# A change to a kernel

A Trainium2 kernel in raw Bass. Each change is traced through the code before it is run; then its result is given, and at the end why.

## The inputs

From the reference program:

~~~python
D_MODEL = 1024
BATCH = 1
SEQ = 1024
DEPTH = 1
CHUNK = 64
Q_BLOCK = 128
EPS = 1e-6
POOL_WIDTH = D_MODEL // 4
POOL_WINDOWS = (2, 4, 8, 16)
POOL_GROUPS = len(POOL_WINDOWS)
POOL_GROUP = POOL_WIDTH // POOL_GROUPS
GLA_WIDTH = D_MODEL // 4
GLA_HEADS = 4
GLA_HEAD_DIM = GLA_WIDTH // GLA_HEADS
GLA_GATE_RANK = 16
GLA_TAU = 16.0
FOX_WIDTH = D_MODEL - POOL_WIDTH - GLA_WIDTH
FOX_HEAD_DIM = 64
FOX_HEADS = FOX_WIDTH // FOX_HEAD_DIM
D_FF = ((-(-8 * D_MODEL // 3)) + 255) // 256 * 256
IN_SIZES = (POOL_WIDTH,
            GLA_WIDTH, GLA_WIDTH, GLA_WIDTH, GLA_WIDTH,
            GLA_GATE_RANK,
            FOX_WIDTH, FOX_WIDTH, FOX_WIDTH,
            FOX_HEADS)
IN_WIDTH = sum(IN_SIZES)
CTX_LEN = 256
GRID_W = 64
N_MIXERS = 3
N_ATTN = (DEPTH + 2) // N_MIXERS
N_FNET = (DEPTH + 1) // N_MIXERS
N_RWKV = DEPTH // N_MIXERS
NORM_EPS = 1e-6
DA_HEADS = 8
DA_HEAD_DIM = D_MODEL // DA_HEADS // 2
ROPE_BASE = 10000.0
SUBLN_EPS = 1e-5
FN_GROUPS = 8
def setup_inputs(seed=0):
    out = dict(first_inputs(seed))
    for name, value in second_inputs(seed + 1).items():
        if name != "x":
            out[name + "_2"] = value
    return out
def setup_inputs(seed=0):
    import zlib
    import numpy as np
    out = dict(_drawn_inputs(seed))
    spreads = {}
    factors = {'ln1': 3.414,
     'b_a': 3.943,
     'gla_gn': 8.0,
     'ln2': 4.226,
     'ln_f': 2.736,
     'ctx_2': 4.021,
     'c_ctx_2': 2.996,
     'norm_gain_2': 8.0,
     'ada_b_2': 3.912,
     'final_gain_2': 7.858,
     'da_lam_q_2': 8.0,
     'da_lam_k_2': 8.0,
     'da_subln_gain_2': 22.206}
    for name, (base, spread) in spreads.items():
        noise = np.random.default_rng([zlib.crc32(name.encode()), seed]).standard_normal(out[name].shape)
        drawn = base * np.exp(spread * noise) if base else spread * noise
        out[name] = jnp.asarray(drawn.astype(out[name].dtype))
    for name, factor in factors.items():
        out[name] = (out[name] * factor).astype(out[name].dtype)
    return out
~~~

## The kernel

This version passes the check below. Parts that the changes do not touch are left out, as marked.

~~~python
import math
from collections import namedtuple
from contextlib import ExitStack
import numpy as np
import concourse.bass as bass
from concourse import mybir
F32 = mybir.dt.float32
F32R = mybir.dt.float32r
U32 = mybir.dt.uint32
ACT = mybir.ActivationFunctionType
ALU = mybir.AluOpType
AX = mybir.AxisListType
P = 128
D = 1024
KT = D // P
# ... lines 16 to 48 left out
class Core:
    def __init__(self, nc, ctx, dram):
# ... lines 51 to 60 left out
        self.ident = self.sb("ident", [P, P], F32)
# ... lines 62 to 65 left out
        self.psum = ctx.enter_context(nc.psum_tensor("psum", [P, 8 * 512], F32))
        self.ps = [self.psum[:, i * 512:(i + 1) * 512] for i in range(8)]
# ... lines 68 to 76 left out
class Phase:
    def __init__(self, core, name):
        self.core, self.name, self.stack = core, name, ExitStack()
# ... lines 80 to 84 left out
    def sb(self, name, shape, dt):
        return self.stack.enter_context(self.core.nc.sbuf_tensor(f"{self.name}_{name}", shape, dt))
    def sem(self, name):
        return self.core.sem(f"{self.name}_{name}")
class Weights:
    def __init__(self, ph, core, bufs, last, pieces, raws=2):
# ... lines 91 to 93 left out
        self.core, self.bufs, self.last, self.pieces = core, bufs, last, pieces
# ... lines 95 to 117 left out
        before = [x for x in range(c) if self.bufs[x] == b]
# ... lines 119 to 189 left out
class Transposes:
    def __init__(self, ph, core, y, hi, lo, groups, width, gain, bias=None, first_bank=0, slots=None, tmp=None):
        self.core, self.y, self.hi_t, self.lo_t = core, y, hi, lo
        self.groups, self.width, self.gain, self.bias = groups, width, gain, bias
        self.bank, self.slots = (lambda n: core.ps[first_bank + n % 4]), slots or groups * width
# ... lines 195 to 200 left out
    def pe(self, pe, g, ks=range(KT)):
        if 0 in ks:
            pe.wait_ge(self.ready, g + 1)
        for k in ks:
# ... lines 205 to 207 left out
            for t in range(self.width):
                last = pe.transpose(self.bank(n)[:, t * P:(t + 1) * P],
                                    self.y[:, (g * self.width + t) % self.slots, k * P:(k + 1) * P], self.core.ident[:, :])
            last.then_inc(self.turned, 1)
    def act(self, act, g):
        w = self.width * P
        for k in range(KT):
            n = g * KT + k
            act.wait_ge(self.turned, n + 1)
            act.activation(self.hi_t[:, k, g * w:(g + 1) * w], self.bank(n)[:, 0:w], ACT.Identity,
                           scale=self.gain(k), bias=self.bias(k) if self.bias else 0.0).then_inc(self.hi, 1)
    def dve(self, dve, g):
        w = self.width * P
        for k in range(KT):
            n = g * KT + k
            dve.wait_ge(self.hi, n + 1)
            src, hi, lo = self.bank(n)[:, 0:w], self.hi_t[:, k, g * w:(g + 1) * w], self.lo_t[:, k, g * w:(g + 1) * w]
# ... lines 225 to 234 left out
class MixerWeights:
# ... lines 236 to 238 left out
        self.core = core
# ... lines 240 to 245 left out
    def pair(self, i, c, first=False):
        b, use = ((0, i * 2 + 4), (1, i + 5), (0, i * 2 + 5))[c]
# ... lines 248 to 257 left out
        b, use, free = tile
# ... lines 259 to 261 left out
    def round_hi(self, act, tile):
        b, use, _ = tile
        act.wait_ge(self.loaded[b], use * 16 + 16)
        act.activation(self.core.wh[:, b, :], self.core.wraw[:, b, :], ACT.Copy).then_inc(self.hi[b], 1)
    def subtract_lo(self, pool, tile):
        b, use, _ = tile
# ... lines 268 to 270 left out
    def wait_tile(self, pe, tile):
        b, use, _ = tile
# ... lines 273 to 282 left out
def mixers(core, mix, mix_at, gates):
    nc, d, ps = core.nc, core.d, core.ps
    PAIRS, UNITS = 4, 16
    SLOTS, PIECE_BANK, O_BANK, FIRST_BANKS = 32, 7, 6, (6, 7)
# ... lines 287 to 294 left out
    with Phase(core, "fox") as ph, Phase(core, "gla") as pg, Phase(core, "gate") as pa, Phase(core, "in") as pi:
# ... lines 296 to 364 left out
        s_u, s_pool, s_pooled, s_pm = (pa.sem(n) for n in ("u_copied", "pool_step", "pooled", "pool_mm"))
# ... lines 366 to 371 left out
        s = {n: ph.sem(n) for n in names.split()}
# ... lines 373 to 387 left out
        with nc.Block() as block:
            @block.sync
            def _(sync):
# ... lines 391 to 419 left out
            def _(pool):
# ... lines 421 to 427 left out
                def lag_sum(c, n):
                    lag, q = ((1, 0), (2, 64))[n] if c == 0 else ((1, 0), (2, 0), (4, 0), (8, 64))[n]
                    src, dst = u[:, c, :] if n == 0 else pool_bufs[(n - 1) % 2], pool_bufs[n % 2]
                    if n == 0:
                        pool.wait_ge(s_u, 2 * c + 2)
# ... lines 433 to 471 left out
                pool.dma_start(core.ident[:, :], d["shape_consts"][:, K_ID:K_ID + P]).then_inc(s_first, 16)
# ... lines 473 to 490 left out
            def _(act):
# ... lines 492 to 560 left out
                def stage(n, p, bank=PIECE_BANK):
                    act.wait_ge(ws.piece_done, ws.done(n, p))
                    act.activation(st[:, p // 2, half(p)], ps[bank][:, :], ACT.Copy).then_inc(s["staged"], 1)
# ... lines 564 to 570 left out
                def v_hi(n, j):
                    act.wait_ge(s["v_turned"], 2 * n + j + 1)
                    act.activation(v[0][:, 4 * j:4 * j + 4, :], ps[PIECE_BANK][:, :].rearrange("p (t m) -> p t m", t=4),
# ... lines 574 to 593 left out
                def pool_copy(m):
                    act.wait_ge(ws.piece_done, ws.pool_done(m))
                    act.activation(u[:, m // 2, half(m)], ps[PIECE_BANK][:, :], ACT.Copy).then_inc(s_u, 1)
                def pool_scale(m):
                    c = m // 2
                    act.wait_ge(s_pm, m + 1)
                    act.activation(mix[:, c, half(m)], ps[PIECE_BANK][:, :], ACT.Copy,
                                   scale=core.cols[:, C_POOL + c:C_POOL + c + 1]).then_inc(s_u, 1)
# ... lines 602 to 654 left out
                act.activation(idr[:, :], core.ident[:, :], ACT.Copy)
# ... lines 656 to 712 left out
            def _(dve):
# ... lines 714 to 753 left out
                def states(pr):
# ... lines 755 to 757 left out
                    for n in range(NCH - 1):
                        if n % 8 == 0:
                            dve.wait_ge(s_kv, 4 * pr + n // 4 + 2)
                        bank, c0 = ps[2 * (n // 8) + n % 2], n % 8 // 2 * P
                        for h in range(2):
                            r = slice(h * DH, (h + 1) * DH)
                            last = dve.scalar_tensor_tensor(
                                state[r, n + 1, r], state[r, n, r], dec[r, n:n + 1],
                                bank[r, c0 + h * DH:c0 + (h + 1) * DH], ALU.mult, ALU.add)
# ... lines 767 to 808 left out
                def v_lo(n, j):
                    dve.wait_ge(s["v_hi"], 2 * n + j + 1)
                    dve.tensor_tensor(v[1][:, 4 * j:4 * j + 4, :], ps[PIECE_BANK][:, :].rearrange("p (t m) -> p t m", t=4),
# ... lines 812 to 933 left out
            def _(pe):
# ... lines 935 to 957 left out
                def turn_k_and_v(pr):
# ... lines 959 to 963 left out
                    for n in range(4):
# ... lines 965 to 969 left out
                        for t in range(4):
                            at = ((n % 2) * 4 + t) * P
                            last = pe.transpose(ps[n][:, t * P:(t + 1) * P], src[:, at:at + P], core.ident[:, :])
# ... lines 973 to 997 left out
                    for t in range(4 * hf, 4 * hf + 4):
                        out = ps[4 + hf][:, (t % 4) * P:(t % 4 + 1) * P]
                        for c in range(2):
                            ch = 2 * t + c
                            pe.matmul(out[:, c * CHUNK:(c + 1) * CHUNK], state[:, ch, :],
                                      qx[:, ch * CHUNK:(ch + 1) * CHUNK], start=(c == 0), stop=False)
                        for h in range(2):
                            r = slice(h * DH, (h + 1) * DH)
                            last = pe.matmul(out[r, :], vt[:, t, r], att[:, h, t, :], start=False, stop=True)
                    last.then_inc(s_om, 1)
                def sums_of_squares(pr):
                    for n in range(2):
                        pe.wait_ge(s_oev, 4 * pr + 2 * n + 2)
                        pe.matmul(ps[4 + n][:, :], blk[:, :], sq[:, half(n)], start=True, stop=True).then_inc(s_sm, 1)
                def contract(n, p, k):
                    if k == 0:
                        if p % 2 == 0:
                            ws.wait_tile(pe, ws.pair(n, p // 2))
                        if p:
                            pe.wait_ge(s["staged"], 6 * n + p)
                        else:
                            pe.wait_ge(s["v_done"], 2 * n)
                    ws.contract(pe, ws.pair(n, p // 2), ps[PIECE_BANK][:, :], (p % 2) * HALF, k)
                def contract_pool(m, k):
                    if k == 0:
                        if m % 2 == 0:
                            ws.wait_tile(pe, ws.pool(m // 2))
                        if m:
                            pe.wait_ge(s_u, m)
                        else:
                            pe.wait_ge(s["v_done"], 2 * PAIRS)
                    ws.contract(pe, ws.pool(m // 2), ps[PIECE_BANK][:, :], (m % 2) * HALF, k)
                def mix_pool(m):
                    pe.wait_ge(s_pooled, m // 2 + 1)
                    pe.wait_ge(s_u, 4 + m)
                    pe.matmul(ps[PIECE_BANK][:, :], wp[:, m // 2, :], u[:, m // 2, half(m)], start=True, stop=True)\
                      .then_inc(s_pm, 1)
                def turn_v(n, j):
                    if j == 0:
                        pe.wait_ge(s["staged"], 6 * n + 6)
                    else:
                        pe.wait_ge(s["v_done"], 2 * n + 1)
                    for t in range(4):
                        at = (4 * j + t) * P
                        last = pe.transpose(ps[PIECE_BANK][:, t * P:(t + 1) * P], st[:, 2, at:at + P], core.ident[:, :])
                    last.then_inc(s["v_turned"], 1)
                def score(i, h, qb):
                    pe.wait_ge(s["probs"], i * UNITS + h * 8 + qb + 1)
                    if qb == 0:
                        pe.wait_ge(s["pt_lo"], nth_pt(i, h, 0, 0) + 1)
                        pe.wait_ge(s["f_rows"], 2 * i + h + 1)
                    c0 = slice(qb * P, (qb + 1) * P)
                    keys = (qb + 1) * P
                    for a in range(0, keys, HALF):
                        n = min(HALF, keys - a)
                        at = 1024 * (qb % 2) + a
                        out = core.psum[:, at:at + n]
                        qk.multiply(pe, out, h, c0, slice(a, a + n), stop=(a + n < keys))
                    pe.matmul(core.psum[:, at + n - P:at + n], idr[:, :], ngr[:, :], start=False, stop=True)\
                      .then_inc(s["scored"], 1)
                def turn(i, h, g, kt):
                    n = nth_pt(i, h, g, kt)
                    if kt == 0:
                        pe.wait_ge(s["scaled"], i * UNITS + h * 8 + 4 * g + 6)
                    if third_of(g, kt):
                        pe.wait_ge(s["probs"], i * UNITS + h * 8 + 9)
                    pe.wait_ge(s["pt_lo"], n + 3 - back(g, kt))
                    for b in range(max(kt - 4 * g, 0), 4):
                        last = pe.transpose(turn_bank(g, kt)[:, b * P:(b + 1) * P],
                                            block_of(4 * g + b)[:, kt * P:(kt + 1) * P], core.ident[:, :])
                    last.then_inc(s["pt_turned"], 1)
                def times_v(i, h, g, kt):
                    n = nth_pt(i, h, g, kt)
                    c0 = max(kt - 4 * g, 0) * P
                    if kt == 0:
                        pe.wait_ge(s["o_read"], i * 4 + h * 2 + g + 1)
                    pe.wait_ge(s["pt_lo"], n + 3)
                    out = ps[O_BANK][:, c0:HALF]
                    hi, lo = turned_hi(g, kt)[:, c0:HALF], turned_lo(g, kt)[:, c0:HALF]
                    pe.matmul(out, v[0][:, kt, :], hi, start=(kt == 0), stop=False)
# ... lines 1078 to 1083 stand in the diff
                    pe.wait_ge(s["k_copied"], 2 * i + 2)
                    for slot in range(SLOTS):
                        h, j = slot // 16, slot % 16
                        if slot == 16:
# ... lines 1088 to 1093 stand in the diff
                            for p, k in units[slot][:FIRST_IN_SLOT[j]]:
                                contract(i + 1, p, k)
                        if 4 < j <= 8:
                            times_v(i, h, 0, j - 5)
                        if not more:
                            for m, k in pool_units.get(slot, ()):
                                contract_pool(m, k)
                        if 4 <= j < 8:
                            turn(i, h, 0, j - 4)
                        if j >= 8:
                            for kt in second_turns[j]:
                                turn(i, h, 1, kt)
                        if j > 8:
                            times_v(i, h, 1, j - 9)
                        if more:
                            for p, k in units[slot][FIRST_IN_SLOT.get(j, 0):]:
                                contract(i + 1, p, k)
                            if slot == 29:
                                turn_v(i + 1, 0)
                        elif slot in POOL_MIX:
                            mix_pool(POOL_MIX.index(slot))
                    times_v(i, 1, 1, 7)
                    if more:
                        turn_v(i + 1, 1)
                pe.wait_ge(s_first, 48)
                for g in range(2):
                    tr.pe(pe, g)
                project(0, 20)
                low_rank()
                project(20, 82)
                turn_k_and_v(0)
                project(82, 88)
                attend(0)
                project(88, 93)
                keys_times_values(0)
                project(93, 103)
                outputs(0, 0)
                project(103, 110)
                outputs(0, 1)
                project(110, 117)
                sums_of_squares(0)
                project(117, 138)
                turn_k_and_v(1)
                project(138, 143)
                attend(1)
                project(143, 148)
                keys_times_values(1)
                project(148, 158)
                outputs(1, 0)
                project(158, 166)
                outputs(1, 1)
                project(166, 173)
                sums_of_squares(1)
                project(173, 192)
                turn_v(0, 0)
                turn_v(0, 1)
                pe.wait_ge(s["consts_r"], 1)
                pe.wait_ge(s_rs, 6)
                pairs(pe, body)
class RowProjection:
    EARLY, ORDER, LATE, ON_DVE = (2, 3), (4, 5, 6, 0, 1, 7, 2, 3), (4, 5, 6, 0, 1, 7), (4, 6)
    ON_POOL = (5, 0, 1, 7, 2, 3)
    def __init__(self, ph, core, feat, w_src, raw, wh, wl):
        self.core, self.feat, self.w_src, self.raw, self.wh, self.wl = core, feat, w_src, raw, wh, wl
        self.loaded = [ph.sem(f"row_loaded{k}") for k in range(KT)]
        self.fhi, self.flo, self.whi, self.wlo, self.wlo_dve = (
            ph.sem(n) for n in ("feat_hi", "feat_lo", "row_hi", "row_lo", "row_lo_dve"))
        self.early, self.mm, self.read = ph.sem("early_mm"), ph.sem("tile_mm"), ph.sem("tile_read")
    def sync(self, sync):
        for k in self.ORDER:
            sync.dma_start(self.raw[:, k, :], self.w_src[k, :, :]).then_inc(self.loaded[k], 16)
    def act(self, act):
        def features(n):
            for k in self.LATE[3 * n:3 * n + 3]:
                act.activation(self.core.hh[:, k, :], self.feat[:, k, :], ACT.Copy).then_inc(self.fhi, 1)
        features(0)
        for n, k in enumerate(self.ORDER):
            act.wait_ge(self.loaded[k], 16)
            act.activation(self.wh[:, k, :], self.raw[:, k, :], ACT.Copy).then_inc(self.whi, 1)
            if n == 0:
# ... lines 1174 to 1230 left out
class ModulatedTurn:
    ON_ACT = (1, 3, 6)
    def __init__(self, ph, core, rows, hi, lo, tmp, gain, bias):
        self.core, self.rows, self.hi_t, self.lo_t, self.tmp, self.gain, self.bias = core, rows, hi, lo, tmp, gain, bias
        self.ready, self.turned, self.hi, self.lo, self.whole_act, self.whole_dve = (
            ph.sem(n) for n in ("t_ready", "t_turned", "t_hi", "t_lo", "t_whole_act", "t_whole_dve"))
    def bank(self, n):
        return self.core.ps[n % 4][:, :]
    def pe(self, pe, g, k):
# ... lines 1240 to 1244 left out
        for t in range(4):
            last = pe.transpose(self.bank(n)[:, t * P:(t + 1) * P], self.rows[:, t, k * P:(k + 1) * P], self.core.ident[:, :])
        last.then_inc(self.turned, 1)
    def act(self, act, g, k):
        n = g * KT + k
        act.wait_ge(self.turned, n + 1)
        act.activation(self.hi_t[:, k, g * HALF:(g + 1) * HALF], self.bank(n), ACT.Identity,
                       scale=self.gain(k), bias=self.bias(k)).then_inc(self.hi, 1)
        if k in self.ON_ACT:
            if n >= 2:
                act.wait_ge(self.lo, n - 1)
            act.activation(self.tmp[:, n % 2, :], self.bank(n), ACT.Identity, scale=self.gain(k), bias=self.bias(k))\
               .then_inc(self.whole_act, 1)
    def dve(self, dve, g, k):
# ... lines 1259 to 1262 left out
        else:
# ... lines 1264 to 1266 left out
            dve.tensor_scalar(self.tmp[:, n % 2, :], self.bank(n), self.gain(k), self.bias(k), ALU.mult, ALU.add)\
# ... lines 1268 to 1272 left out
SecondHalf = namedtuple("SecondHalf", "sync pool act dve pe turn add scaled squares means roots inverse normalised whole "
                        "s_t s_add s_ss s_x s_x3 s_st3 s_hc s_gate_st mm wlo ahi alo raw_at hc x3_row row_loaded s_x1")
def second_half(core, ph, pg, pd, mix, mix_at, hid, hid_at):
    nc, d, ps = core.nc, core.d, core.ps
# ... lines 1277 to 1325 left out
    s_row, s_add, s_ss2, s_ms2, s_rt2, s_rec, s_mean = (
# ... lines 1327 to 1335 left out
    nothing = lambda _: None
    def rounds(eng, g, body, stages=()):
        first = len(stages) if g else 1
# ... lines 1339 to 1345 left out
    def sync_program(sync):
# ... lines 1347 to 1388 left out
        for g in range(2):
# ... lines 1390 to 1398 left out
            def store_gate(_):
# ... lines 1400 to 1402 left out
            def load_x1(_):
# ... lines 1404 to 1407 left out
            def store_x3(_):
# ... lines 1409 to 1454 left out
    def squares(act, t, j):
        act.wait_ge(s_t if j else s_add, t + 1)
# ... lines 1457 to 1530 left out
    def add(dve, t):
# ... lines 1532 to 1534 left out
        dve.tensor_tensor(rows(t), core.psum[:, (t % 4) * 1024:(t % 4 + 1) * 1024], rows(t), ALU.add).then_inc(s_add, 1)
# ... lines 1536 to 1672 left out
    def pe_program(pe):
        ws.start_pieces(pe)
        op.pe_first(pe)
        first, second = range(0, 4), range(4, KT)
# ... lines 1677 to 1713 left out
        for k in range(KT):
            for t in range(2):
                last = pe.transpose(ctx_bank(k)[:, t * P:(t + 1) * P], ctx[:, t, k * P:(k + 1) * P], core.ident[:, :])
# ... lines 1717 to 1729 left out
        for g in range(2):
            def body(i, first, last):
                if g and last:
                    for t in range(4):
                        if t == 3:
                            pe.wait_ge(s_add, 6)
# ... lines 1736 to 1744 left out
                for b in range(2):
# ... lines 1746 to 1748 left out
                    for t in (0, 2, 3, 1) if first and b == 0 and g == 0 else range(4):
                        if g == 0 and first and b == 0 and t < 2:
                            pe.wait_ge(s_prod if t else s_silu, 2 * FT + 2)
                        if g and first and b == 0:
                            pe.wait_ge(s_add, t + 1)
# ... lines 1754 to 1756 left out
    return SecondHalf(sync_program, pool_program, act_program, dve_program, pe_program, turn, add, scaled, squares, means,
                      roots, inverse, normalised, whole, s_t, s_add, s_ss2, s_x, s_x3, s_st3, s_hc, s_gate_st, mm, wlo, ahi, alo,
# ... lines 1759 to 1785 left out
class HeadWeights:
    BUF = {"q": 0, "k": 1, "z": 0, "v": 1}
    SOURCE = {"q": 0, "k": 1, "v": 2, "z": 3}
    PIECES, FIRST = 10, 3
    def __init__(self, ph, core):
        self.core = core
# ... lines 1792 to 1828 left out
def differential_attention(core, ph, mix_at, lead):
    nc, d, ps, hc = core.nc, core.d, core.ps, lead.hc
# ... lines 1831 to 1836 left out
    TURN_BANK, O_BANK, SS_BANK, VT_BANK = (7, 6, 5), (0, 3), (4, 7), (4, 2, 6)
    TURNS = len(TURN_BANK)
    VT = ((0, 4), (4, 4), (8, 2))
    def spread(units, slots):
        share, spent, out = sum(u[2] for u in units) / slots, 0.0, [[] for _ in range(slots)]
# ... lines 1842 to 1847 left out
    chunks += [[] for _ in range(STEPS - SHARING)]
    end = [max(n for n in range(STEPS) if (p, KT - 1) in chunks[n]) for p in range(5)]
    z_and_v = spread([(p, k, 0.5 if p == 7 else 0.75 if p == 5 else 1.0) for p in range(5, 10) for k in range(KT)], 16)
    z_alone = spread([(p, k, 1.0) for p in range(5, 7) for k in range(KT)], 10) + [[] for _ in range(6)]
# ... lines 1852 to 1854 left out
    if True:
# ... lines 1856 to 1873 left out
        first_hi, first_lo = ({c: place(f"first_{c}_{n}", [P, D], 16 + 8 * m + 4 * j, F32R) for m, c in enumerate("kz")}
# ... lines 1875 to 1897 left out
        OUT_BANKS = ((1, 1), (0, 4), (5, 1), (3, 4))
# ... lines 1899 to 1901 left out
        so = {n: ph.sem(f"out_{n}") for n in ("w_hi_act w_hi_dve w_lo feat_hi feat_lo_pool feat_lo_dve mm read summed squares "
                                              "means roots inverse y_ready stored row gain").split()}
        ACT_ROWS, POOL_FEATURES = 4, 4
        s_first_loaded, s_first_hi, s_first_lo = ({c: ph.sem(f"first_{c}_{n}") for c in "kz"} for n in ("loaded", "hi", "lo"))
        FIRST = {"q0": ("q", 0, 4), "v0": ("v", 0, 5), "k0": ("k", 0, 6), "vc": ("v", CONTEXT, 7), "kc": ("k", CONTEXT, 4),
                 "k1": ("k", 1, 5), "v1": ("v", 1, 0), "q1": ("q", 1, 7)}
        first_done = {name: n + 1 for n, name in enumerate(FIRST)}
        ROTATED, SPLIT = ("q0", "k0", "k1", "q1"), ("q0", "k0", "kc", "k1", "q1")
        FIRST_VT_BANK = (6, 2, 6)
        FIRST_ROPE = {"q0": 16, "k0": 16, "k1": 32, "q1": 32}
        def first_bank(name):
            c, part, bank = FIRST[name]
            if part != CONTEXT:
                return ps[bank][:, :]
            return ps[bank][:, 0:CTX]
        names = ("rope cos_term shuffled sin_term rotated qk_hi qk_done v_copied z_copied z_done v_turned v_hi v_done "
                 "score0 score1 max0 max1 prob0 prob1 rsum nl comb scaled pt_turned pt_hi pt_lo pv_done o_copied ss_done ln "
                 "rstd o_step o_ready o_stored")
        s = {n: ph.sem(n) for n in names.split()}
# ... lines 1921 to 1932 left out
        with nc.Block() as block:
            @block.sync
            def _(sync):
# ... lines 1936 to 2029 left out
            def _(pool):
# ... lines 2031 to 2095 left out
            def _(act):
# ... lines 2097 to 2153 left out
                def z_copy(h, j):
                    act.wait_ge(ws.piece_done, ws.done(h, 5 + j))
                    act.wait_ge(s["o_ready"], 2 * h + j + 1)
                    act.activation(zs[:, j * HALF:(j + 1) * HALF], ps[BANK[5 + j]][:, :], ACT.Copy).then_inc(s["z_copied"], 1)
                def silu_z(h, j):
                    o = slice(j * HALF, (j + 1) * HALF)
                    act.wait_ge(s["z_copied"], 2 * h + j + 1)
# ... lines 2161 to 2247 left out
                def first_split(name):
                    c, part, _ = FIRST[name]
# ... lines 2250 to 2293 left out
                first_split("q0")
# ... lines 2295 to 2321 left out
            def _(dve):
# ... lines 2323 to 2450 left out
                def first_rest(name):
                    c, part, _ = FIRST[name]
# ... lines 2453 to 2479 left out
                first_terms("q0")
# ... lines 2481 to 2486 left out
                first_rest("q0")
# ... lines 2488 to 2503 left out
                def scaled_sum(n, t, o, banks):
                    dve.wait_ge(so["mm"], n + 1)
                    width = (o.stop - o.start) // len(banks)
                    for j, bank in enumerate(banks):
                        c = slice(o.start + j * width, o.start + (j + 1) * width)
                        last = dve.tensor_tensor(y[:, t, c], bank, gt[:, c], ALU.mult)
# ... lines 2510 to 2513 left out
                def out_banks(t):
                    bank, step = OUT_BANKS[t % 4]
                    if step == 1:
                        return [core.psum[:, bank * HALF:(bank + 2) * HALF]]
                    return [ps[bank][:, :], ps[bank + step][:, :]]
# ... lines 2519 to 2548 left out
            def _(pe):
# ... lines 2550 to 2555 left out
                        if early:
                            pe.wait_ge(s_first_lo[c], 1)
                        if p == 0 or TILE[p - 1] != c:
                            ws.wait_tile(pe, h, c)
                        if p < 2:
                            pe.wait_ge(s["prob0"], h * 8 + 1)
                        elif p < 5:
                            pe.wait_ge(s["shuffled"], 4 * h + p - 1)
                        elif p == 5:
                            pe.wait_ge(s["v_done"], 3 * h + 3)
                        else:
                            pe.wait_ge(s["ln"], 2 * h + 1)
                            pe.wait_ge(s["shuffled"], 4 * h + 4)
                    hi, lo = (hc[0], hc[1]) if ctx else (core.hh, core.hl)
                    n, at = (CTX, 0) if ctx else (HALF, FROM[p] * HALF)
                    ws.contract(pe, c, ps[BANK[p]][:, 0:n], hi, lo, at, n, k, (first_hi[c], first_lo[c]) if early else None)
                def contract_v(h, j, k):
                    ctx = V_FROM[j] == CONTEXT
                    if k == 0:
                        if j == 0:
                            ws.wait_tile(pe, h, "v")
                        if j == 2:
                            pe.wait_ge(s["v_copied"], 3 * h + 1)
                        else:
                            pe.wait_ge(s["z_copied"], 2 * h + j - 1)
                    hi, lo = (hc[0], hc[1]) if ctx else (core.hh, core.hl)
                    n, at = (CTX, 0) if ctx else (HALF, V_FROM[j] * HALF)
                    ws.contract(pe, "v", ps[V_BANK[j]][:, 0:n], hi, lo, at, n, k)
                def turn_v(h, j, banks=VT_BANK):
                    at, n = VT[j]
                    pe.wait_ge(s["v_copied"], 3 * h + 3)
                    for t in range(n):
                        last = pe.transpose(ps[banks[j]][:, t * P:(t + 1) * P], vT[:, (at + t) * P:(at + t + 1) * P],
                                            core.ident[:, :])
                    last.then_inc(s["v_turned"], 1)
                def score(h, qb, z, early):
                    pe.wait_ge(s[f"prob{z}"], h * 8 + qb + 1)
                    if qb == 0 and z == 0:
                        pe.wait_ge(s["qk_done"], 10 * h + (8 if early else 10))
                        pe.wait_ge(s["v_done"], 3 * h + 2)
                    if early and qb == 4 and z == 0:
                        pe.wait_ge(s["qk_done"], 10)
                    if qb == 0 and z == 1:
                        pe.wait_ge(s["o_copied"], 4 * h + 1)
                    for a in range(0, NKEY, HALF):
                        n = min(HALF, NKEY - a)
                        out = core.psum[:, 1536 * z + a:1536 * z + a + n]
                        last = qk.multiply(pe, out, z, slice(qb * P, (qb + 1) * P), slice(a, a + n))
                    last.then_inc(s[f"score{z}"], 1)
                def turn(h, n, more):
                    g, kt = n // NKT, n % NKT
                    if kt == 0:
                        pe.wait_ge(s["scaled"], h * 8 + 4 * g + 6)
                    if n == 0 and more:
                        pe.wait_ge(s["v_copied"], 3 * h + 6)
                    elif n == 0:
                        pe.wait_ge(s["z_copied"], 2 * h + 2)
                    if n == 2:
                        pe.wait_ge(s["prob1"], h * 8 + 9)
                    pe.wait_ge(s["pt_lo"], STEPS * h + n + 1)
                    for b in range(4):
                        last = pe.transpose(ps[TURN_BANK[n % TURNS]][:, b * P:(b + 1) * P],
                                            pr[:, 4 * g + b, kt * P:(kt + 1) * P], core.ident[:, :])
                    last.then_inc(s["pt_turned"], 1)
                def times_v(h, n):
                    g, kt = n // NKT, n % NKT
                    if kt == 0:
                        pe.wait_ge(s[f"prob{g}"], h * 8 + 9)
                    pe.wait_ge(s["pt_lo"], STEPS * h + n + 1 + TURNS)
                    out = ps[O_BANK[g]][:, :]
                    pe.matmul(out, v[0][:, kt, :], turned_hi(n), start=(kt == 0), stop=False)
                    pe.matmul(out, v[0][:, kt, :], turned_lo(n), start=False, stop=False)
                    pe.matmul(out, v[1][:, kt, :], turned_hi(n), start=False, stop=(kt == NKT - 1))\
                      .then_inc(s["pv_done"], 1)
                def squares(h, g):
                    pe.wait_ge(s["o_copied"], 2 * (2 * h + g) + 3)
                    pe.matmul(ps[SS_BANK[g]][:, :], ones[:, :], rt[:, :], start=True, stop=True)\
                      .then_inc(s["ss_done"], 1)
                def scores(h, tail, more):
                    for slot in range(16):
# ... lines 2636 to 2641 stand in the diff
                            else:
                                contract_v(h + 1, p - 7, k)
                def out_wait(t, k):
                    pe.wait_ge(so["w_lo"], k + 1)
                    if k < POOL_FEATURES:
                        pe.wait_ge(so["feat_lo_pool"], k + 1)
                    else:
                        pe.wait_ge(so["feat_lo_dve"], k - POOL_FEATURES + 1 + (k == LAST and t >= 4))
                    if k == 0 and t == 0:
                        pe.wait_ge(s["prob0"], 8 * HEADS2 + 1)
                    if k == 0 and t == 1:
                        pe.wait_ge(s["o_copied"], 4 * LAST + 3)
                        pe.wait_ge(s["ln"], 2 * LAST + 2)
                    if k == 0 and t == 2:
                        pe.wait_ge(s["pt_lo"], STEPS * HEADS2 + TURNS)
                    if k == 0 and t == 3:
                        pe.wait_ge(s["o_copied"], 4 * LAST + 5)
                        pe.wait_ge(s["ln"], 2 * LAST + 3)
                    if k == 0 and t >= 4:
                        pe.wait_ge(so["read"], t - 3)
                def out_products(t, k, cs=range(2)):
                    bank, step = OUT_BANKS[t % 4]
                    o = slice(t * P, (t + 1) * P)
                    for f, w, m in ((core.hh, out_hi, 0), (core.hh, out_lo, 1), (core.hl, out_hi, 2)):
                        for c in cs:
                            last = pe.matmul(ps[bank + c * step][:, :], f[:, k, o], w[k][:, c * HALF:(c + 1) * HALF],
                                             start=(k == 0 and m == 0), stop=(k == KT - 1 and m == 2))
                    if k == KT - 1:
                        last.then_inc(so["mm"], 1)
                def out_unit(t, k):
                    out_wait(t, k)
                    out_products(t, k)
                def values(h, more):
                    if more:
                        for p, k in before:
                            contract(h + 1, p, k)
                    turn(h, 0, more)
                    turn(h, 1, more)
                    for n in range(STEPS):
                        if n + 2 < STEPS:
                            turn(h, n + 2, more)
                        if n:
                            times_v(h, n)
                        if more:
                            for p, k in chunks[n]:
                                contract(h + 1, p, k)
                            if n in (16, 17):
                                if n == 16:
                                    pe.wait_ge(s["ln"], 2 * h + 2)
                                else:
                                    pe.wait_ge(s["shuffled"], 4 * h + 8)
                                turn_v(h + 1, n - 16)
                        if not more and n in OUT_STEPS:
                            out_unit(*OUT_STEPS[n])
                        if n == 0:
                            times_v(h, 0)
                        if n == 11:
                            squares(h, 0)
                    if more:
                        turn_v(h + 1, 2)
                def first(name, ks=range(KT), split=False):
                    c, part, _ = FIRST[name]
                    hi, lo = (hc[0], hc[1]) if part == CONTEXT else (core.hh, core.hl)
                    n, at = (CTX, 0) if part == CONTEXT else (HALF, part * HALF)
                    for k in ks:
                        if split:
                            pe.wait_ge(rows.lo, part * KT + k + 1)
                        own = (first_hi[c], first_lo[c]) if c == "k" else None
                        ws.contract(pe, c, first_bank(name), hi, lo, at, n, k, own)
# ... lines 2711 to 2720 stand in the diff
                pe.wait_ge(s_first_lo["k"], 1)
                first("k0", range(0, 2))
                for k in range(4):
                    rows.pe(pe, 1, k)
                first("k0", range(2, KT))
                pe.wait_ge(lead.s_hc, 32)
                rows.pe(pe, 1, 4)
                first("vc", range(0, 4))
                rows.pe(pe, 1, 5)
                first("vc", range(4, KT))
                rows.pe(pe, 1, 6)
                pe.wait_ge(s["shuffled"], 1)
                first("kc")
                rows.pe(pe, 1, 7)
                pe.wait_ge(s["v_copied"], 1)
                first("k1", split=True)
                first("v1")
                pe.wait_ge(s["v_copied"], 2)
                first("q1", range(0, 4))
                pe.wait_ge(s["shuffled"], 2)
                turn_v(0, 0, FIRST_VT_BANK)
                turn_v(0, 1, FIRST_VT_BANK)
                first("q1", range(4, KT))
                pe.wait_ge(s["v_done"], 1)
                turn_v(0, 2, FIRST_VT_BANK)
                heads(pe, scores, values)
                out_unit(1, 4)
                squares(LAST, 1)
                out_unit(0, 7)
                for k in range(5, KT):
                    out_unit(1, k)
                for t in range(2, NT - 1):
                    for k in range(KT):
                        out_unit(t, k)
                for k in range(KT):
                    out_wait(NT - 1, k)
                for c in range(2):
                    for k in range(KT):
                        out_products(NT - 1, k, (c,))
def program(nc, d):
    with ExitStack() as ctx:
        core = Core(nc, ctx, d)
        with ExitStack() as first:
            mix_at = next_place(nc)
            mix = first.enter_context(nc.sbuf_tensor("mix", [P, KT, SEQ], F32))
            with ExitStack() as rows:
                gate_rows = rows.enter_context(nc.sbuf_tensor("gate_rows", [P, SEQ], F32))
                mixers(core, mix, mix_at, gate_rows)
            core.clear_semaphores()
            hid_at = next_place(nc)
            hid = first.enter_context(nc.sbuf_tensor("hid", [P, FT, SEQ], F32))
            with Phase(core, "wo") as po, Phase(core, "gu") as pg, Phase(core, "down") as pd, Phase(core, "diff") as ph:
                lead = second_half(core, po, pg, pd, mix, mix_at, hid, hid_at)
                differential_attention(core, ph, mix_at, lead)
def feature_tiles(w):
    k, n = w.shape[0] // P, w.shape[1] // P
    return np.ascontiguousarray(w.reshape(k, P, n, P).transpose(2, 1, 0, 3).reshape(n, P, k * P))
def column(v):
    return v.reshape(-1, P).T
def shape_constants():
    c = np.zeros((P, NK), np.float32)
    p = np.arange(P)
    c[:, K_ID:K_ID + P] = np.eye(P)
    c[:, K_BLK:K_BLK + P] = p[:, None] // DH == p[None, :] // DH
    c[:, K_NEG:K_NEG + P] = np.where(p[None, :] > p[:, None], np.float32(NEG), 0)
    for t in range(2):
        window = np.where(p < 64, (2, 8)[t], (4, 16)[t])
        c[:, K_INVC + 16 * t:K_INVC + 16 * t + 16] = 1.0 / np.minimum(np.arange(1, 17)[None, :], window[:, None])
        c[:, K_INVW + t] = 1.0 / window
    c[:, K_SEL:K_SEL + 8] = p[:, None] % 32 == np.arange(8)[None, :]
    same = (p[:, None] // CHUNK == p[None, :] // CHUNK) & (p[:, None] <= p[None, :])
    mask = np.tile(same.astype(np.uint32), (1, 4))
    n = np.arange(SEQ)
    inv = (np.float32(10000.0) ** (-np.arange(0, 32, 2, dtype=np.float32) / np.float32(32))).astype(np.float32)
    pos = np.stack([n // 64, n % 64]).astype(np.float32)
    ang = (pos[(p % 64) // 32][:, :] * inv[p % 16][:, None]).astype(np.float32)
    sign = np.where((p % 32) < 16, -1.0, 1.0).astype(np.float32)[:, None]
    rope = np.ascontiguousarray(np.stack([np.cos(ang), sign * np.sin(ang)], axis=1).astype(np.float32))
    return c, mask, rope
def layout(i):
# ... lines 2801 to 2805 left out
    pool, gq, gk, gv, gg, ga, fq, fk, fv, ff = np.split(w, np.cumsum([256, 256, 256, 256, 256, 16, 512, 512, 512]), axis=1)
# ... lines 2807 to 2825 left out
    da = np.split(f("da_w_in_2")[0], 4, axis=1)
# ... lines 2827 to 2854 left out
~~~

## The check

Each version is built for the chip and then run in the instruction-level simulator with its race detector on. The run must end, and the outputs must be finite and agree with the reference within bounds. A version can fail by a data race, a semaphore race, a deadlock, NaN or inf, wrong values, a read of memory that it has not written, or a refusal by the build. The simulator fills memory that was never written with NaN and refuses most reads of bytes that still belong to an earlier tile.

## Change 1, to the kernel above

~~~diff
--- before.py
+++ after.py
@@ -1078,6 +1078,9 @@
                     pe.matmul(out, v[0][:, kt, :], lo, start=False, stop=False)
                     pe.matmul(out, v[1][:, kt, :], hi, start=False, stop=(kt == nkt[g] - 1))\
                       .then_inc(s["pv_done"], 1)
+                def busy(bank, n):
+                    for _ in range(n):
+                        pe.transpose(ps[bank][:, 0:P], core.ident[:, :], core.ident[:, :])
                 def body(i, more):
                     pe.wait_ge(s["q_done"], 2 * i + 2)
                     pe.wait_ge(s["k_done"], 2 * i + 2)
@@ -1088,6 +1091,11 @@
                             times_v(i, 0, 1, 7)
                         if j < 8:
                             score(i, h, j)
+                        if slot in (1, 2):
+                            busy(4, 8)
+                        if not more and slot in (20, 24):
+                            pe.wait_ge(s_u, 6)
+                            busy(PIECE_BANK, 10)
                         if slot == 5:
                             pe.wait_ge(s["v_done"], 2 * i + 2)
                         if more and j in FIRST_IN_SLOT:
@@ -2636,6 +2644,8 @@
                         score(h, slot // 2, slot % 2, not tail)
                         if slot == 0 and tail:
                             squares(h - 1, 1)
+                        if not more:
+                            busy(5, 5)
                         for p, k in (z_and_v if more else z_alone)[slot]:
                             if p < 7:
                                 contract(h, p, k, not tail)
@@ -2711,10 +2721,16 @@
                 rows = lead.turn
                 pe.wait_ge(lead.s_add, 7)
                 ws.wait_tile(pe, 0, "q")
+                def busy(bank, n):
+                    for _ in range(n):
+                        pe.transpose(ps[bank][:, 0:P], core.ident[:, :], core.ident[:, :])
                 for k in range(4):
                     rows.pe(pe, 0, 4 + k)
                     first("q0", (k,), split=True)
-                first("q0", range(4, KT), split=True)
+                pe.wait_ge(lead.s_add, 8)
+                for k in range(4, KT):
+                    busy(7, 6)
+                    first("q0", (k,), split=True)
                 ws.wait_tile(pe, 0, "v")
                 first("v0")
                 pe.wait_ge(lead.s_add, 8)
~~~

### Trace

1. The diff, hunk by hunk.
 - Hunk 1 defines `busy(bank, n)` in the `mixers` PE program: n transposes of `core.ident` into `ps[bank][:, 0:P]`, with no wait and no increment.
 - Hunk 2 calls `busy(4, 8)` in slots 1 and 2 of every pair. In the last pair it waits `s_u` >= 6 and calls `busy(PIECE_BANK, 10)` (bank 7) in slots 20 and 24.
 - Hunk 3 calls `busy(5, 5)` in `scores` of differential attention after each `score`, when `not more`.
 - Hunk 4 defines a second `busy`, adds `pe.wait_ge(lead.s_add, 8)`, and splits `first("q0", range(4, KT), split=True)` into four calls, each after `busy(7, 6)`.

2. Operands. `core.ident` is [128, 128] F32 in SBUF, and the output is 128 F32 columns of one PSUM bank. This is the form of the existing `pe.transpose(..., core.ident[:, :])` calls, with the identity as data too. The Trainium skill's PSUM page has an fp32 transpose writing its input dtype, which fits an F32 bank. In `mixers`, `pe.wait_ge(s_first, 48)` stands before the first transposes, so `ident` is loaded. In differential attention, `scores` is defined before `busy`, but `heads(pe, scores, values)` runs after the `def busy` of hunk 4, so the name is bound at the call.

3. Hunk 2, bank 4, first pair. Who last used bank 4? `outputs` writes `ps[4 + hf]` and `sums_of_squares` writes `ps[4 + n]`. The lines that read those sums are left out. PE passes `pe.wait_ge(s_rs, 6)` before `pairs(pe, body)`. This wait plausibly stands for the readers being finished, but its incrementing line is not shown.

4. Hunk 2, bank 4, later pairs. Does the previous pair's turned tile still sit there unread? After its slots `body` calls `times_v(i, 1, 1, 7)`, which waits `pt_lo` >= n + 3 for that pair's last n. `turn` waits n + 3 - back, consistent with a starting count of 2, so n + 3 means the low half of tile n is finished. Those turned tiles are therefore consumed before slot 1 of the next pair. In slots 1 and 2, `score` writes `1024 * (qb % 2) + a`, which is banks 0 to 3; the O bank is 6 and the piece bank is 7. The next `turn` starts at slot 4 on the same PE queue, where matmuls complete in program order. Nothing printed holds live data in bank 4 there.

5. Hunk 2, bank 7. `s_u` counts four `pool_copy` increments, then one for each `pool_scale`; `mix_pool(m)` waits 4 + m. So 6 means scales 0 and 1 have read bank 7. All four pool contractions are over by then, because `mix_pool(0)` already needs 4. The access is sound, and the wait can be met, if mixes 0 and 1 are issued before slot 20 and mix 2 not before slot 24. The values of `POOL_MIX` are left out, so this stays open and carries no verdict.

6. Hunk 3, which buffers own bank 5? `score` writes `core.psum[:, 1536 * z + a:1536 * z + a + n]` for a in steps of HALF = 512 up to NKEY. `VT = ((0, 4), (4, 4), (8, 2))` covers 10 key tiles of 128, so NKEY is 1280 (1024 plus a context of 256). For z = 0: columns 0:512, 512:1024, 1024:1280, which are banks 0, 1 and the first half of 2. For z = 1: 1536:2048, 2048:2560, 2560:2816, which are banks 3, 4 and the first half of 5. Bank 5 begins at 5 * 512 = 2560, so `ps[5][:, 0:128]` is columns 2560:2688, the z = 1 scores of keys 1024 to 1151.

7. Does other code confirm that? `TURN_BANK = (7, 6, 5)`, and `turn` has `if n == 2: pe.wait_ge(s["prob1"], h * 8 + 9)`, so the first use of bank 5 as a turn bank waits for all z = 1 probabilities. That matches bank 5 belonging to the z = 1 scores throughout `scores`.

8. Run the slots for the last head.
 - Slot 0: `score(h, 0, 0)` writes banks 0 to 2, then busy writes bank 5. Older use of bank 5 has its own ordering; this slot is not the worst.
 - Slot 1: `score(h, 0, 1)` waits `prob1` >= 8h + 1, writes banks 3 to 5, and its last matmul does `then_inc(s["score1"], 1)`. Next on the PE queue come five transposes into columns 2560:2688.
 - Slot 2: `score(h, 1, 0)` waits only on `prob0`, then five more into the same columns.
 - Slot 3: `score(h, 1, 1)` waits `prob1` >= 8h + 2, the first wait in this stretch for the z = 1 reader of block 0.
 - A middle slot, 9, and the last, 15, repeat slot 1 with qb = 4 and 7.

9. Could a wait keep the reader out? Between the `score1` increment and the busy transposes in slot 1 there is only `if slot == 0 and tail` and `if not more`, with no wait. The reader of the z = 1 scores (semaphores `max1`, `prob1`, lines left out) is released by `score1`, while PE goes straight on to overwrite 128 of its columns. Program order on PE holds the two writes in order; it says nothing about a reader on another engine. The skill's PSUM page adds that a TensorE write and a read of the same bank and quadrant at once raise a collision. If the transposes land first, that reader takes identity values in place of scores. No schedule with the reader between the two writes is enforced.

10. Hunk 4, bank 7. Its previous content is the row sums: `add(dve, t)` reads `(t % 4) * 1024` onward, so t = 7 reads banks 6 and 7. The new `pe.wait_ge(lead.s_add, 8)` means t = 7 has been added. It can likely be met: the unchanged code waits for the same value shortly after, following `first("v0")`, though that alone does not show that the add needs none of the PE work in between. `rows.pe` uses banks 0 to 3, q0 uses bank 4, and `vc` takes bank 7 later on the same queue. Closed by that wait. Splitting the range into single k calls keeps the order of k and the `rows.lo` waits.

11. Weighing. The bank 4 and hunk 4 calls look ordered, and the bank 7 calls in `mixers` depend on slots not printed. The `busy(5, 5)` of hunk 3 overwrites live z = 1 scores right after releasing their reader, in every odd slot of the last head, with nothing ordering the two. Wrong values would follow as well, but the race detector should report the unordered PSUM accesses first. The forecast is a data race in bank 5.

Verdict before the run: it fails with a data race (chance of passing: 4 in 100).

### Result

The version failed with a data race.

~~~text
PsumBankConflict: PSUM bank conflict (core 0): DVE READ(psum) and the earlier PE WRITE(psum) both use PSUM bank 5, partitions 0-31, and nothing orders them: the earlier instruction is PE instruction #9669 and engine DVE is only synchronized with PE instructions through #9649.
Prior Instruction I-11086 :  PE Matmult out=[dt.float32@psum_set+2560:[[4096, 128], [1, 128]]] in=[dt.float32@ident_set:[[128, 128], [1, 128]], dt.float32@ident_set:[[128, 128], [1, 128]]] start_tensor_calc=True stop_tensor_calc=True is_transpose=True tile_size=(128, 128) tile_position=(0, 0) 
Current Instruction I-7468 : DVE TensorReduce wait:S[diff_score1]>=57 out=[dt.float32@diff_neg_max_set+1:[[4, 128], [1, 1]]] in=[dt.float32@psum_set+1536:[[4096, 128], [1, 1280]]] op=AluOpType.max axis=AxisListType.X negate=True  update:S[diff_max1]++1
~~~

## Trying a fix

Steps 6, 8 and 9 found it: PE's ident transpose #9669 writes column 2560 of bank 5, unordered with the DVE reduce of 1280 columns from 1536, which `diff_score1` >= 57 orders only through #9649. Filler must precede its slot's score, after that score's waits.

~~~diff
--- before.py
+++ after.py
@@ -2597,5 +2597,5 @@
                                             core.ident[:, :])
                     last.then_inc(s["v_turned"], 1)
-                def score(h, qb, z, early):
+                def score(h, qb, z, early, fill=0):
                     pe.wait_ge(s[f"prob{z}"], h * 8 + qb + 1)
                     if qb == 0 and z == 0:
@@ -2606,4 +2606,5 @@
                     if qb == 0 and z == 1:
                         pe.wait_ge(s["o_copied"], 4 * h + 1)
+                    busy(3 * z + 2, fill)
                     for a in range(0, NKEY, HALF):
                         n = min(HALF, NKEY - a)
@@ -2642,9 +2643,7 @@
                 def scores(h, tail, more):
                     for slot in range(16):
-                        score(h, slot // 2, slot % 2, not tail)
+                        score(h, slot // 2, slot % 2, not tail, 0 if more else 5)
                         if slot == 0 and tail:
                             squares(h - 1, 1)
-                        if not more:
-                            busy(5, 5)
                         for p, k in (z_and_v if more else z_alone)[slot]:
                             if p < 7:
~~~

The five transposes now stand between a score's waits and its products, in bank 2 for z = 0 and bank 5 for z = 1. The same score then overwrites those columns before its increment, so no reader meets filler. No semaphore count changes. The run had already passed the mixers and the q0 filler without a conflict. The remaining risk is the unprinted `qk.multiply`, which likely starts a fresh group in each bank, and a wrong value elsewhere that the stop hid. Chance of passing: 91 in 100.

The patched version passed the check.

The pass bears out that filler placed after a score's waits and before its products meets no reader of the earlier scores; the patched version was not run on a chip. This cures the fault and keeps all five transposes per slot, at the price of placement: they follow the `prob0` or `prob1` wait and no longer occupy PE before it. "Filler must precede its slot's score" is too strong: a wait on `prob1` before later filler would also order bank 5. That `qk.multiply` starts a fresh group in each bank rests on left-out lines.

## Why change 1 failed

The rule comes from the code and the message: a wait on a matmul's increment does not order PE writes issued after it. Before the change, `score` touched bank 5 again only after its `prob1` wait. The Trainium skill's PSUM page says that a TensorE write and a VectorE read of one bank and quadrant at once raise an error, and colliding readers mostly get wrong data; no chip run is shown.

The trace in hindsight. Steps 6 to 9 decided it, and they hold: the column sums put bank 5 inside the z = 1 scores, and step 9 found no wait between `score1` and the transposes.

Steps 3 to 5 rested on left-out lines: what increments `s_rs`, the starting count behind `pt_lo`, and the values of `POOL_MIX`. The patched version keeps the calls on bank 4 and on `PIECE_BANK` in `mixers`, and those on bank 7 before each of the last four k steps of q0. It passed with all of them in place, so those doubts did no harm in the simulator. The wrong values named as a consequence in steps 9 and 11 were not shown, because the run stopped at the conflict.

To carry over. When PE writes to PSUM, such as transposes that only keep the engine busy, are added after a matmul that releases a reader, compute every bank that the released reader spans and look for a wait on that reader before the new write, because the reader's wait on the matmul does not cover later PE writes.
